# A change to a kernel

A Trainium2 kernel in raw Bass. Each change is traced through the code before it is run; then its result is given, and at the end why.

## The inputs

From the reference program:

~~~python
D_MODEL = 1024
BATCH = 1
SEQ = 512
DEPTH = 2
DEC_BATCH = 1
DEC_SEQ = 64
PAST_LEN = 512
CHUNK = 64
CONV_WIDTH = 3
D_CONV = D_MODEL
N_HEADS = 8
QK_NOPE = 128
QK_ROPE = 64
QK_DIM = QK_NOPE + QK_ROPE
V_DIM = D_MODEL // N_HEADS
Q_LORA = 384
KV_LORA = 256
D_FF = 4 * D_MODEL
ROPE_THETA = 10000.0
EPS = 1e-6
Q_BLOCK = 128
SM_SCALE = QK_DIM ** -0.5
NEG_INF = -1e30
OFF_C = D_CONV
OFF_X = 2 * D_CONV
OFF_Q = 3 * D_CONV
OFF_KV = OFF_Q + Q_LORA
OFF_PE = OFF_KV + KV_LORA
OFF_GA = OFF_PE + QK_ROPE
OFF_GB = OFF_GA + D_MODEL
D_IN = OFF_GB + D_MODEL
kernel_name = "hybrid_shortconv_mla_stream_step"
_drawn_inputs = setup_inputs
def setup_inputs(seed: int = 0) -> dict:
    key = jax.random.key(seed)
    ks = jax.random.split(key, 24)
    f32 = jnp.float32
    def nrm(k, shape, scale):
        return jax.random.normal(k, shape, f32) * scale
    def gain(k, n):
        return 1.0 + 0.05 * jax.random.normal(k, (DEPTH, n), f32)
    return {
        "x_prompt": nrm(ks[0], (BATCH, SEQ, D_MODEL), 1.0),
        "x_sample": nrm(ks[1], (DEC_BATCH, DEC_SEQ, D_MODEL), 1.0),
        "cache_ckv": nrm(ks[2], (DEPTH, DEC_BATCH, PAST_LEN, KV_LORA), 1.0),
        "cache_kpe": nrm(ks[3], (DEPTH, DEC_BATCH, PAST_LEN, QK_ROPE), 1.0),
        "state_conv": nrm(ks[4], (DEPTH, DEC_BATCH, CONV_WIDTH - 1, D_CONV), 1.0),
        "w_in": nrm(ks[5], (DEPTH, D_MODEL, D_IN), D_MODEL ** -0.5),
        "conv_w": nrm(ks[6], (DEPTH, CONV_WIDTH, D_CONV), CONV_WIDTH ** -0.5),
        "w_uq": nrm(ks[7], (DEPTH, Q_LORA, N_HEADS * QK_DIM), Q_LORA ** -0.5),
        "w_uk": nrm(ks[8], (DEPTH, KV_LORA, N_HEADS * QK_NOPE), KV_LORA ** -0.5),
        "w_uv": nrm(ks[9], (DEPTH, KV_LORA, N_HEADS * V_DIM), KV_LORA ** -0.5),
        "w_o": nrm(ks[10], (DEPTH, D_MODEL, D_MODEL), D_MODEL ** -0.5),
        "w1": nrm(ks[11], (DEPTH, D_MODEL, D_FF), D_MODEL ** -0.5),
        "w2": nrm(ks[12], (DEPTH, D_FF, D_MODEL), D_FF ** -0.5),
        "g_pre_mix": gain(ks[13], D_MODEL),
        "g_post_mix": gain(ks[14], D_MODEL),
        "g_pre_ffn": gain(ks[15], D_MODEL),
        "g_post_ffn": gain(ks[16], D_MODEL),
        "g_q": gain(ks[17], Q_LORA),
        "g_kv": gain(ks[18], KV_LORA),
    }
def setup_inputs(seed=0):
    import zlib
    import numpy as np
    out = dict(_drawn_inputs(seed))
    spreads = {}
    factors = {'g_q': 8.0}
    for name, (base, spread) in spreads.items():
        noise = np.random.default_rng([zlib.crc32(name.encode()), seed]).standard_normal(out[name].shape)
        drawn = base * np.exp(spread * noise) if base else spread * noise
        out[name] = __import__('jax').numpy.asarray(drawn.astype(out[name].dtype))
    for name, factor in factors.items():
        out[name] = (out[name] * factor).astype(out[name].dtype)
    return out
~~~

## The kernel

This version passes the check below. Parts that the changes do not touch are left out, as marked.

~~~python
from contextlib import ExitStack
import numpy as np
import concourse.bass as bass
from concourse import mybir
F32 = mybir.dt.float32
F32R = mybir.dt.float32r
ALU = mybir.AluOpType
ACT = mybir.ActivationFunctionType
AXX = mybir.AxisListType.X
P = 128
D = 1024
DEPTH = 2
NP_, NS_ = 512, 64
NT = NP_ + NS_
NH = 288
PAST = 512
HEADS = 8
QL, KL = 384, 256
NOPE, ROPE = 128, 64
QK = NOPE + ROPE
# ... lines 21 to 27 stand in the diff
KT = NP_ // P
GROUPS = DFF // 512
N_P1, N_HEAD, N_WO, N_GRP = 6, 5, 8, 4
NB = N_P1 + N_HEAD * HEADS + N_WO + 2 * N_GRP * GROUPS
SLOT_P1 = [4, 2, 5, 6, 3, 7]
SLOT_HD = [1, 2, 3, 0, 4]
# ... lines 34 to 68 left out
def r_p1(half, b):
    return P1_ORDER.index((half, b))
def r_hd(e, i, s):
# ... lines 72 to 83 stand in the diff
    return 0 if g < 2 else min(g - 1, STEPS - 1)
G_PRE, G_POST, G_FF, G_FPOST, G_Q, G_KV, G_CONV = 0, 8, 16, 24, 32, 35, 37
NG = 37 + 24
SWE, SWO = 1536, 1152
UQ, UK, UV, UKT, UPE = 0, 384, 640, 896, 1152
PO = [0, 128, 384, 768]
PTO = [0, 512, 896, 1152]
PCOLS = sum(P * (t + 1) for t in range(KT))
C_ID, C_ONE, C_EPS, C_GAIN = 0, P, 2 * P, 2 * P + 1 + NG
# ... lines 93 to 106 left out
def square_slots():
    slots, users = {}, {}
    for value, (name, half, k) in enumerate(ALL_SQ, 1):
        if k == 0:
            continue
        ring, n = ("latent", 2) if name in ("cq", "kv") else ("x", 4)
# ... lines 113 to 117 left out
def square(L, name, half, k):
    order = P1_SQ + MID_SQ + (TAIL_SQ if L < DEPTH - 1 else LAST_SQ)
    if L < 0:
        return FIRST_SQ.index((name, half, k)) + 1
    return KC + L * len(LAYER_SQ) + order.index((name, half, k)) + 1
def sum_at(L, name):
    return len(SUMS) * L + SUMS.index(name) + 1
def root(L, name):
    return len(ROOTS) * L + ROOTS.index(name) + 1
def latent_sum(L, name):
    return len(LATENT_SUMS) * L + LATENT_SUMS.index(name) + 1
# ... lines 129 to 131 left out
def bank(L, idx):
    return (L * RING + idx) % 4
class Plan:
    def __init__(self, nc, ctx):
        self.nc = nc
        self.memory()
        self.ring = ctx.enter_context(nc.psum_tensor("ring", [P, 4, 512], F32))
        self.att = ctx.enter_context(nc.psum_tensor("att", [P, 4 * 512], F32))
        def semaphore(name):
            return ctx.enter_context(nc.semaphore(name))
# ... lines 142 to 166 left out
        self.ring_full = semaphore("ring_full")
        self.ring_free = semaphore("ring_free")
        self.w2_full = semaphore("w2_full")
        self.w2_free = semaphore("w2_free")
        self.sum_full = semaphore("sum_full")
        self.ms_scaled = semaphore("ms_scaled")
        self.rx2_made = semaphore("rx2_made")
        self.squared = semaphore("squared")
        self.summed = semaphore("summed")
        self.rooted = semaphore("rooted")
# ... lines 177 to 182 stand in the diff
        self.key_swapped = semaphore("key_swapped")
        self.key_turned = semaphore("key_turned")
# ... lines 185 to 200 left out
        self.row_max = semaphore("row_max")
# ... lines 202 to 209 left out
        self.conv_first = semaphore("conv_first")
# ... lines 211 to 216 left out
        self.s_max = semaphore("s_max")
        self.s_exped = semaphore("s_exped")
# ... lines 219 to 235 left out
        self.dve_own = semaphore("dve_own")
# ... lines 237 to 240 left out
    def memory(self):
        start = (self.nc.sbuf_base + 31) // 32 * 32
        top = self.nc.sbuf_usable_end
        mark = [start]
        def put(name, shape, dt=F32):
            size = (4 * int(np.prod(shape[1:])) + 31) // 32 * 32
            at = mark[0]
            mark[0] = at + size
            assert mark[0] <= top, f"{name} ends {mark[0] - top} bytes past the end"
            return self.nc.alloc_sbuf_tensor_at(name, shape, dt, offset=at)
        def split(name, shape, raw=False):
            hi = put(name + "_hi", shape, F32R)
            at = mark[0]
            lo = put(name + "_lo", shape, F32R)
            if not raw:
                return hi, lo
            return hi, lo, self.nc.alloc_sbuf_tensor_at(name + "_raw", shape, F32, offset=at)
# ... lines 258 to 263 stand in the diff
        self.my = put("my", [P, KC, NT])
        self.sh, self.sl, self.sraw = split("small", [P, SWE], raw=True)
        self.wh, self.wl, self.wraw = split("w", [P, 5, 1024], raw=True)
        p1 = mark[0]
        self.qah, self.qal = split("q_abs", [P, CC, HEADS * NS_])
        self.qph, self.qpl = split("q_pe_sample", [ROPE, HEADS * NS_])
# ... lines 270 to 273 left out
        mark[0] = tables
        self.ss, self.sq = put("ss", [P, 2, NH]), put("sq", [P, 2, NH])
        mark[0] = shared
        self.cqh, self.cql = split("cqn", [P, QC, NT])
        self.kvh, self.kvl = split("ckv", [P, CC, NT])
# ... lines 279 to 287 left out
        self.mx, self.nmx = put("mx", [P, KT]), put("nmx", [P, KT])
        self.rs, self.ri = put("rs", [P, KT]), put("ri", [P, KT])
        self.gb, self.ga = put("gb", [P, NT]), put("ga", [P, NT])
        self.cv = put("cv", [P, NT + 2])
        self.u = put("u", [P, NT + 4])
# ... lines 293 to 300 stand in the diff
        self.kv = put("kv", [P, CC, NT])
        self.kpe = put("kpe", [P, NT])
        self.sq1 = put("sq1", [P, 2, NH])
        self.rope1_t, self.rope1_s = put("rope1_t", [P, NH]), put("rope1_s", [P, 2, NH])
        assert mark[0] <= tables
        mark[0] = shared
# ... lines 307 to 309 left out
        mark[0] = after_latents
        self.nah, self.nal, self.naraw = split("cache_n", [P, 5, KL], raw=True)
        self.ps = put("probs_s", [P, NT])
# ... lines 313 to 315 left out
        self.stat = put("stat_s", [P, 4])
        sample_end = mark[0]
        mark[0] = (top - 2 * 3 * 4096) // 32 * 32
        slots = mark[0]
        mark[0] = (slots - 4 * 2 * NH) // 32 * 32
        assert sample_end <= mark[0]
        self.sqx = put("sqx", [P, 2, NH])
        mark[0] = slots
        self.w8h, self.w8l, self.w8raw = split("w8", [P, 3, 1024], raw=True)
        mark[0] = shared
# ... lines 326 to 336 left out
    def gain(self, L, c):
        return self.const(C_GAIN + L * NG + c)
def full(L, idx):
    return L * RING + (idx + 1)
def may_fill(L, idx):
    return L * RING + (idx + 1)
def freed(L, idx):
    return L * RING + (idx + 5)
# ... lines 345 to 362 left out
def cols(s):
    return slice(NH * s, NH * (s + 1))
# ... lines 365 to 368 left out
class Own:
    def __init__(self, dve, sem, base):
        self.dve, self.sem, self.base, self.n = dve, sem, base, 0
    def step(self, ins):
        ins.then_inc(self.sem, 1)
        self.n += 1
    def wait(self, back=0):
        self.dve.wait_ge(self.sem, self.base + (self.n - back))
# ... lines 377 to 382 left out
        pl = Plan(nc, ctx)
# ... lines 384 to 389 left out
def loads(nc, block, pl, x_in, consts, tables, blocks, small, uv, cache_t, cache_n, cache_pe, x_out):
    @block.sync
    def _(sp):
# ... lines 393 to 409 left out
        for L in range(DEPTH):
            if L > 0:
                for b, j in ((0, 0), (1, 1), (2, 1), (3, 2), (4, 2), (5, 3)):
                    sp.wait_ge(pl.w2_full, w2_filled(L - 1, GROUPS - 1, 8 + 2 * j + 1))
                    slot_load(L, b, SLOT_P1[b])
                sp.wait_ge(pl.s_valued, L * 4)
# ... lines 416 to 422 stand in the diff
                sp.wait_ge(pl.ring_full, full(L, r_p1(1, b)))
                slot_load(L, n_head(0, i), SLOT_HD[i])
            for p in range(HEADS // 2):
                for e in range(2):
                    for i in range(N_HEAD):
                        if i == 2:
                            sp.wait_ge(pl.absorbed, L * HEADS + p * 2 + (e + 1))
# ... lines 430 to 435 left out
                        sp.wait_ge(pl.ring_full, p * 20 + full(L, r_hd(e, i, 1)))
# ... lines 437 to 511 left out
        for L in range(DEPTH):
# ... lines 513 to 515 left out
def scalar_engine(nc, block, pl, x_in, kv_out, kpe_out, conv_out):
    act = nc.scalar
    @block.scalar
    def _(eng):
        def weight_hi(L, n, s, use):
            eng.wait_ge(pl.slots[s], (L * SLOT_USES[s] + use) * 16)
            hi, _, raw = pl.slot(s)
# ... lines 523 to 527 left out
        def small_hi(L, j, n, more=0):
# ... lines 529 to 538 left out
        def norm_square(src, L, name, half, m):
            value = square(L, name, half, m)
            square_of(src, value, pl.sq_slot(SQ_SLOTS[value][0]) if m else None, pl.ss[:, half, :])
        def latent_square(src, L, name, half, k):
            value, part = square(L, name, half, k), 2 * (name == "kv") + half
            square_of(src, value, pl.sq1[:, SQ_SLOTS[value][0], :] if k else None, pl.ss1[:, part, :])
        def rooted(dst, src, width):
            act.activation(dst, src, ACT.Sqrt, scale=1.0 / width, bias=pl.const(C_EPS)).then_inc(pl.rooted, 1)
        def ring_root(dst, L, idx):
            eng.wait_ge(pl.ring_full, full(L, idx))
            rooted(dst, pl.ring[:, bank(L, idx), 0:NH], D)
# ... lines 550 to 559 stand in the diff
                eng.wait_ge(pl.x_new, new)
            else:
                eng.wait_ge(pl.x_landed[part], 16)
            apart()
            act.activation(pl.xh[:, m, cs], pl.x[:, m, cs], ACT.Copy, scale=col).then_inc(pl.x_hi, 1)
        def next_norm(L, name, m, half, col, new, part=None):
# ... lines 566 to 575 left out
        def first_hi(m):
            if m % 2 == 0:
                eng.wait_ge(pl.x_landed[m // 2], 16)
            act.activation(pl.xh[:, m, cols(0)], pl.x[:, m, cols(0)], ACT.Copy,
                           scale=pl.const(C_GAIN + G_PRE + m)).then_inc(pl.x_hi, 1)
# ... lines 581 to 588 left out
        p1_hi(0, 1)
        first_square(KC - 2)
        first_square(KC - 1)
# ... lines 592 to 604 stand in the diff
                src = pl.ring[:, bank(L, idx), 0:NH]
                kpe = pl.kpe[:, cols(half)]
                act.activation(kpe, src, ACT.Copy).then_inc(pl.ring_free, 1)
                eng.wait_ge(pl.ring_free, freed(L, idx))
                rope_halves(kpe, pl.rope1_s[:, half, :], pl.key_swapped)
            def key_hi(half):
                eng.wait_ge(pl.key_roped, 2 * L + half + 1)
                act.activation(pl.keh[:, cols(half)], pl.kpe[:, cols(half)], ACT.Copy).then_inc(pl.key_hi, 1)
            def pre_root(half, name):
                eng.wait_ge(pl.sum_full, sum_at(L, name))
                act.activation(pl.rx2[:, cols(half)], sum_tile(pl, name), ACT.Identity, scale=1.0 / D,
                               bias=pl.const(C_EPS)).then_inc(pl.rooted, 1)
# ... lines 617 to 627 stand in the diff
            def next_square(m):
                norm_square(pl.x[:, m, cols(0)], L - 1, "next", 0, m)
            p1_hi(L, 3)
            if L > 0:
                for m in range(5):
                    next_square(m)
                sum_root(pl.rx2[:, cols(1)], L - 1, "post_b")
# ... lines 635 to 648 stand in the diff
            pre_root(0, "pre_a")
            next_b(3)
            next_b(4)
            latent_out(4, 0)
            next_b(5)
# ... lines 654 to 676 stand in the diff
                        return L * (HEADS * per_head) + p * (2 * per_head) + (e * per_head + j + 1)
                    def ring_freed(i, half):
                        return p * 20 + freed(L, r_hd(e, i, half))
                    def next_weight(i):
# ... lines 681 to 683 left out
                        hi, _, raw = pl.slot(s)
                        act.activation(hi, raw, ACT.Copy).then_inc(pl.weights_hi, 1)
# ... lines 686 to 708 left out
                    if e == 0:
# ... lines 710 to 719 left out
                        for hh in range(2):
                            rows = slice(64 * hh, 64 * hh + 64)
# ... lines 722 to 726 left out
                    eng.wait_ge(pl.ring_free, ring_freed(1, 1))
                    act.activation(pl.ga[:, :], pl.ga[:, :], ACT.Tanh, scale=0.5).then_inc(pl.gated, 1)
# ... lines 729 to 731 left out
                    to = slice(p * 128 + 64 * e, p * 128 + 64 * (e + 1))
                    act.activation(pl.qah[:, :, to], pl.att[:, 1536:1664].rearrange("p (c q) -> p c q", c=2),
                                   ACT.Copy).then_inc(pl.abs_hi, 1)
# ... lines 735 to 741 stand in the diff
                    n = SWO if e == 0 else SWE
                    act.activation(pl.sh[:, 0:n], pl.sraw[:, 0:n], ACT.Copy).then_inc(pl.small_hi, 1)
                    for k, (src, at, n) in enumerate(TURNED):
                        eng.wait_ge(pl.turned, of_head(3, k))
                        act.activation(pl.pth[:, at:at + n], pl.att[:, src:src + n], ACT.Copy) \
                            .then_inc(pl.turned_hi, 1)
                    eng.wait_ge(pl.ring_free, ring_freed(3, 1))
# ... lines 749 to 751 left out
                    act.activation(pl.cv[:, :], pl.u[:, 0:NT + 2], ACT.Copy,
                                   scale=conv_weight(pl, L, p, e, 0)).then_inc(pl.conv_first, 1)
# ... lines 754 to 767 left out
            act.activation(pl.cth[:, :, :], pl.ctraw[:, :, :], ACT.Copy).then_inc(pl.cache_hi, 1)
            act.activation(pl.kch[:, :], pl.kcraw[:, :], ACT.Copy).then_inc(pl.cache_hi, 1)
            eng.wait_ge(pl.nat_landed, L * 16 + 16)
            act.activation(pl.nah[:, 0:4, :], pl.naraw[:, 0:4, :], ACT.Copy).then_inc(pl.cache_hi, 1)
            eng.wait_ge(pl.new_turned, L + 1)
            act.activation(pl.nah[0:NS_, 4, :], pl.att[0:NS_, 1536:1792], ACT.Copy).then_inc(pl.cache_hi, 1)
            eng.wait_ge(pl.ring_full, full(L, r_hd(HEADS - 1, 4, 1)))
            eng.wait_ge(pl.merged, L * HEADS + HEADS)
            for k in range(HEADS):
# ... lines 777 to 784 stand in the diff
                act.activation(pl.tsh[0:NS_, 4, :], pl.att[0:NS_, 576:704], ACT.Copy).then_inc(pl.s_thi, 1)
            def s_context_hi(t):
                eng.wait_ge(pl.s_context, L * 4 + t + 1)
                act.activation(pl.och[:, :, :], pl.att[:, 1664:1920].rearrange("p (c q) -> p c q", c=2), ACT.Copy) \
                    .then_inc(pl.s_chi, 1)
            def s_merged_hi(t):
                eng.wait_ge(pl.s_merged, L * 4 + t + 1)
                act.activation(pl.xh[:, 2 * t:2 * t + 2, NP_:NT], pl.my[:, 2 * t:2 * t + 2, NP_:NT], ACT.Copy,
                               scale=0.5).then_inc(pl.x_hi, 1)
            def wo_square(m):
                eng.wait_ge(pl.ring_free, freed(L, WO_A[m]))
                norm_square(pl.my[:, m, cols(0)], L, "wo", 0, m)
            def wo_out_b(m):
                eng.wait_ge(pl.ring_full, full(L, WO_B[m]))
# ... lines 799 to 942 left out
    at = SUM_AT[name]
# ... lines 944 to 946 left out
    at = (0, 128, 512, 1024)[t]
# ... lines 948 to 950 left out
def vector_engine(nc, block, pl):
    dve = nc.vector
    @block.vector
    def _(eng):
        def minus(out, a, hi):
            return dve.tensor_tensor(out, a, hi.bitcast(F32), ALU.subtract)
# ... lines 957 to 962 left out
        def x_split(L, m, half, pre, value):
            cs = cols(half)
# ... lines 965 to 968 left out
        def residual(own, half, post, pre, value, between=None):
            cs = cols(half)
# ... lines 971 to 982 left out
        def add(value, ss, sq):
# ... lines 984 to 989 left out
        def norm_add(L, name, half, m):
            value = square(L, name, half, m)
            add(value, pl.ss[:, half, :], pl.sq_slot(SQ_SLOTS[value][0]) if m else None)
        def latent_add(L, name, half, k):
            value, part = square(L, name, half, k), 2 * (name == "kv") + half
# ... lines 995 to 1006 left out
        own = Own(eng, pl.dve_own, 0)
        for L in range(DEPTH):
            def rx2_of(half, name):
# ... lines 1010 to 1039 stand in the diff
                minus(pl.kel[:, cs], pl.kpe[:, cs], pl.keh[:, cs]).then_inc(pl.key_lo, 1)
            def x_b(m):
                return x_part(L, X_NXB + m)
            def small_lo(value, n):
                eng.wait_ge(pl.small_hi, value)
                minus(pl.sl[:, 0:n], pl.sraw[:, 0:n], pl.sh[:, 0:n]).then_inc(pl.small_lo, 1)
# ... lines 1046 to 1053 left out
            def p1_between(m):
                if m == 0:
                    next_add(5)
                    next_add(6)
# ... lines 1058 to 1070 stand in the diff
                    pre_add(2)
                elif m == 6:
                    kv_add(0, 0)
# ... lines 1074 to 1082 left out
            if L > 0:
                for m in range(5):
                    next_add(m)
                eng.wait_ge(pl.rooted, root(L - 1, "post_b"))
                own.step(dve.reciprocal(pl.rx2[:, cols(1)], pl.rx2[:, cols(1)]))
                own.wait()
                residual(own, 1, lambda m: pl.gain(L - 1, G_FPOST + m), lambda m: pl.gain(L, G_PRE + m), x_b,
                         between=p1_between)
            else:
                for m in range(KC + 2):
                    if m >= 2:
                        x_split(L, m - 2, 1, pl.gain(L, G_PRE + m - 2), x_b(m - 2))
# ... lines 1095 to 1120 stand in the diff
                        return L * (HEADS * per_head) + p * (2 * per_head) + (e * per_head + j + 1)
                    def entry(i, half):
                        eng.wait_ge(pl.ring_full, p * 20 + full(L, r_hd(e, i, half)))
                        return pl.ring[:, bank(L, r_hd(e, i, half)), 0:NH]
                    def head_out(dst, i, half, factor):
                        src = entry(i, half)
                        dve.tensor_tensor(dst, src, factor[:, cols(half)], ALU.mult).then_inc(pl.ring_free, 1)
                    def own_ring(i, half):
                        eng.wait_ge(pl.ring_free, p * 20 + freed(L, r_hd(e, i, half)))
                    def next_weight(i):
                        n = n_head(e, 4) if i == 0 else n_head(e + 1, i - 1)
                        eng.wait_ge(pl.weights_hi, L * NB + p * 10 + (n + 1))
                        hi, lo, raw = pl.slot(SLOT_HD[4 if i == 0 else i - 1])
                        minus(lo, raw, hi).then_inc(pl.weights_lo, 1)
                    def proj_lo(j, lo, src, hi):
                        eng.wait_ge(pl.proj_hi, of_head(4, j))
                        minus(lo, src, hi).then_inc(pl.proj_lo, 1)
                    for half in range(2):
# ... lines 1139 to 1145 stand in the diff
                    head_out(pl.gb[:, cols(0)], 0, 0, pl.rx)
                    head_out(pl.gb[:, cols(1)], 0, 1, pl.rx)
                    next_weight(0)
# ... lines 1149 to 1153 left out
                    if e == 0:
                        for half in range(2):
                            cs, src = cols(half), pl.att[:, 512 * half:512 * half + NH]
# ... lines 1157 to 1166 left out
                            minus(pl.pel[:, cs], pl.rope_t[:, :], pl.peh[:, cs]).then_inc(pl.rope_lo, 1)
# ... lines 1168 to 1172 left out
                    dve.tensor_tensor(pl.qal[:, :, to], pl.att[:, 1536:1664].rearrange("p (c q) -> p c q", c=2),
                                      pl.qah[:, :, to].bitcast(F32), ALU.subtract).then_inc(pl.abs_lo, 1)
                    for t in range(KT):
                        eng.wait_ge(pl.scored, of_head(4, max(t, 1)))
                        own.step(dve.memset(score_tile(pl, t)[0:CH, P * (t + 1) - CH:P * (t + 1)], NEG))
                    for t in range(KT):
# ... lines 1179 to 1185 stand in the diff
                    own.wait()
                    for t in range(KT):
                        tile = pl.probs[:, PO[t]:PO[t] + P * (t + 1)]
                        dve.tensor_scalar(tile, tile, pl.ri[:, t:t + 1], None, ALU.mult).then_inc(pl.normed, 1)
                    head_out(pl.cv[:, cols(1)], 2, 1, pl.rx2)
# ... lines 1191 to 1197 left out
                    minus(pl.sl[:, 0:n], pl.sraw[:, 0:n], pl.sh[:, 0:n]).then_inc(pl.small_lo, 1)
# ... lines 1199 to 1259 left out
            def cache_lo(i, lo, src, hi):
                eng.wait_ge(pl.cache_hi, L * 4 + i + 1)
                minus(lo, src, hi).then_inc(pl.cache_lo, 1)
# ... lines 1263 to 1266 left out
            cache_lo(3, pl.nal[0:NS_, 4, :], pl.att[0:NS_, 1536:1792], pl.nah[0:NS_, 4, :])
            for k in range(HEADS):
                merged_lo(x_part(L, X_WOB + k), k, slice(NH, NP_))
            def s_max(t):
# ... lines 1271 to 1277 stand in the diff
                own.wait()
                dve.tensor_scalar(pl.ps[:, :], pl.ps[:, :], pl.stat[:, 3:4], None, ALU.mult).then_inc(pl.s_normed, 1)
            def s_turned_lo(t):
                eng.wait_ge(pl.s_thi, L * 4 + t + 1)
                minus(pl.tsl[:, 0:4, :], pl.att[:, 1024:1536].rearrange("p (k q) -> p k q", k=4), pl.tsh[:, 0:4, :])
                minus(pl.tsl[0:NS_, 4, :], pl.att[0:NS_, 576:704], pl.tsh[0:NS_, 4, :]).then_inc(pl.s_tlo, 1)
# ... lines 1284 to 1487 left out
def tensor_engine(nc, block, pl):
    pe = nc.tensor
    ones, ident = pl.const(C_ONE, P), pl.const(C_ID, P)
    att = pl.att
# ... lines 1492 to 1500 left out
    ALL = slice(0, P)
    @block.tensor
    def _(eng):
        def norm_sum(L, idx, half, value):
            eng.wait_ge(pl.ring_free, may_fill(L, idx))
            eng.wait_ge(pl.summed, value + 2)
            pe.matmul(pl.ring[:, bank(L, idx), 0:NH], ones, pl.ss[:, half, :], start=True, stop=True) \
                .then_inc(pl.ring_full, 1)
# ... lines 1509 to 1514 stand in the diff
        for L in range(DEPTH):
            def block_half(at, idx, s, half, weight=None, x_ready=None, k0=0, k1=KC):
                if k0 == 0:
                    eng.wait_ge(pl.ring_free, at + may_fill(L, idx))
                if weight is not None:
                    eng.wait_ge(pl.weights_lo, weight)
                hi, lo, _ = pl.slot(s)
                out = pl.ring[:, bank(L, idx), 0:NH]
                for k in range(k0, k1):
# ... lines 1524 to 1526 left out
                    last = mm3(pe, out, (hi[:, w], lo[:, w]), rows_of(xs, ALL, k, cols(half)), k == 0, k == KC - 1)
                if k1 == KC:
                    last.then_inc(pl.ring_full, 1)
            def blocks_together(half, todo, x_ready, after=None):
                def part(idx, s, k0, k1):
                    hi, lo, _ = pl.slot(s)
                    for k in range(k0, k1):
                        w = slice(k * P, (k + 1) * P)
                        last = mm3(pe, pl.ring[:, bank(L, idx), 0:NH], (hi[:, w], lo[:, w]),
# ... lines 1536 to 1546 left out
                for idx, s in todo:
                    part(idx, s, KC - 2, KC).then_inc(pl.ring_full, 1)
            def latent_block(half, b):
                weight = lo_made(L, b) if half == 0 else None
                ready = (lambda k: L * 52 + k + 1) if (half, b) == (0, 0) else None
                block_half(0, r_p1(half, b), SLOT_P1[b], half, weight, ready)
            latent_block(0, 0)
            if L > 0:
                post_sum_b(L - 1)
            for b in range(1, 4):
                latent_block(0, b)
# ... lines 1558 to 1574 stand in the diff
                    def of_head(per_head, j):
                        return L * (HEADS * per_head) + p * (2 * per_head) + (e * per_head + j + 1)
# ... lines 1577 to 1580 left out
                    def small_w(at, c):
                        return rows_of(small, ALL, slice(at + c * P, at + (c + 1) * P))
                    def query(at, half):
                        out = att[:, 512 * half:512 * half + NH]
                        for k in range(QC):
                            last = mm3(pe, out, small_w(at, k), rows_of(cqn, ALL, k, cols(half)), k == 0, k == QC - 1)
# ... lines 1587 to 1596 stand in the diff
                                   c == 0, c == CC - 1)
                    last.then_inc(pl.projected, 1)
                    for kt in range(KT):
                        keys = slice(P * kt, P * (kt + 1))
                        for c in range(CC):
                            last = mm3(pe, att[:, 1536 + P * kt:1536 + P * (kt + 1)], rows_of(ckv, ALL, c, keys),
                                       small_w(UV, c), c == 0, c == CC - 1)
                    last.then_inc(pl.projected, 1)
# ... lines 1605 to 1613 left out
                    for c in range(CC):
                        last = mm3(pe, att[:, 1536 + 64 * c:1536 + 64 * (c + 1)], small_w(UKT, c),
# ... lines 1616 to 1626 left out
                    for j, at in enumerate((1536, 0, 512, 768)):
                        for t in range(j, KT):
                            to = at + P * (t - j)
                            last = pe.transpose(att[:, to:to + P], pl.probs[:, PO[t] + P * j:PO[t] + P * (j + 1)], ident)
# ... lines 1631 to 1634 left out
                    for j in range(KT):
                        n = NP_ - P * j
                        last = mm3(pe, att[:, 1024 + P * j:1536], rows_of(v, ALL, slice(P * j, P * (j + 1))),
# ... lines 1638 to 1807 left out
    for L in range(DEPTH):
        at = C_GAIN + L * NG
# ... lines 1810 to 1829 left out
    for L in range(DEPTH):
# ... lines 1831 to 1847 left out
    for L in range(DEPTH):
# ... lines 1849 to 1879 left out
    kv = r["kv_out"].transpose(0, 3, 2, 1).reshape(DEPTH, 1, NT, KL)
# ... lines 1881 to 1884 left out
~~~

## The check

Each version is built for the chip and then run in the instruction-level simulator with its race detector on. The run must end, and the outputs must be finite and agree with the reference within bounds. A version can fail by a data race, a semaphore race, a deadlock, NaN or inf, wrong values, a read of memory that it has not written, or a refusal by the build. The simulator fills memory that was never written with NaN and refuses most reads of bytes that still belong to an earlier tile. The race detector takes semaphore waits and drains, with what follows from them, as order. Queue order serves between TensorE's matmuls and transposes, except in the row-tile case below; on another engine it does not order a compute instruction's write after an earlier compute instruction's read, whatever the distance. It also counts as data races, when nothing orders them, two engines on one PSUM bank and 32-partition quadrant, reads included; two matmuls from different row tiles of one tiling mode into one bank and quadrant; and two Pool instructions in which different Q7 cores both read or both write the same 16 partitions, the cores being counted from each operand's start partition. A wait on an engine's compute instruction covers its earlier compute instructions. Most reads of SBUF or PSUM bytes last written under another tensor's name are refused, padding included.

## Change 1, to the kernel above

~~~diff
--- before.py
+++ after.py
@@ -21,7 +21,6 @@
 DFF = 4 * D
 CH = 64
 EPS = 1e-6
-SCALE = float(QK) ** -0.5
 NEG = -1e30
 KC = D // P
 QC, CC = QL // P, KL // P
@@ -72,12 +71,14 @@
     return HD0 + 10 * e + 2 * i + s
 def r_w1(g, s, j):
     return (FF_A0, FF_B0)[s][j] if g == 0 else (FF_A1, FF_B1)[s][j] if g == 1 else R4 + 8 * (g - 2) + 4 * s + j
-SUM_AT = {"pre_a": 512, "cq_a": 1536, "kv_a": 1024, "pre_b": 0, "cq_b": 512, "kv_b": 1024,
+SUM_AT = {"pre_a": 512, "kv_a": 1024, "pre_b": 0, "kv_b": 1536,
           "wo_a": 1024, "wo_b": 0, "ff_a": 512, "ff_b": 1024, "post_b": 0}
 SUMS = list(SUM_AT)
-LATENT_SUMS = ["cq_a", "kv_a", "cq_b", "kv_b"]
-ROOTS = ["pre_a", "cq_a", "kv_a", "pre_b", "cq_b", "rx_a", "kv_b", "rx_b", "wo_a", "wo_b", "ff_a", "ff_b",
+LATENT_SUMS = ["kv_a", "kv_b"]
+ROOTS = ["pre_a", "kv_a", "pre_b", "rx_a", "kv_b", "rows", "rx_b", "wo_a", "wo_b", "ff_a", "ff_b",
          "post_a", "post_b"]
+ROWS = KT + 1
+ROW_C, ROW_X = 900, 900 + ROWS
 STEPS = GROUPS - 2
 W2N = 16 * STEPS
 def w2_step(g):
@@ -177,6 +178,9 @@
         self.x_hi = semaphore("x_hi")
         self.x_lo = semaphore("x_lo")
         self.x_new = semaphore("x_new")
+        self.query_hi = semaphore("query_hi")
+        self.row_sum = semaphore("row_sum")
+        self.rows_made = semaphore("rows_made")
         self.latent_f = semaphore("latent_f")
         self.latent_hi = semaphore("latent_hi")
         self.latent_lo = semaphore("latent_lo")
@@ -258,6 +262,7 @@
         self.x = put("x", [P, KC, NT])
         self.consts = put("consts", [P, N_CONST])
         self.rx, self.rx2 = put("rx", [P, NT]), put("rx2", [P, NT])
+        self.rows = put("rows", [P, ROWS])
         self.conv_tail = put("conv_tail", [P, KC, 4])
         self.kv_sample = put("kv_sample", [P, CC, NS_])
         self.xh, self.xl = split("xs", [P, KC, NT])
@@ -293,8 +298,8 @@
         self.ybt = put("ybt", [P, NP_])
         self.rope_t, self.rope_s = put("rope_t", [P, NH]), put("rope_s", [P, NH])
         mark[0] = after_latents
-        self.cq = put("cq", [P, QC, NT])
-        self.rk = put("rk", [P, 2, NT])
+        mark[0] += 4 * QC * NT
+        self.rk = put("rk", [P, NT])
         self.ss1 = put("ss1", [P, 4, NH])
         assert mark[0] <= probs
         mark[0] = p1
@@ -416,7 +421,7 @@
             sp.dma_start(pl.sraw[:, :], small[L * 5][:, 0:SWE]).then_inc(pl.small_landed, 16)
             slot_load(L, n_head(0, 0), SLOT_HD[0])
             slot_load(L, n_head(0, 3), SLOT_HD[3])
-            sp.wait_ge(pl.sum_full, sum_at(L, "pre_b"))
+            sp.wait_ge(pl.row_sum, 2 * L + 1)
             sp.dma_start(pl.cos[:, :], tables[0]).then_inc(pl.tables_landed, 16)
             sp.dma_start(pl.sin[:, :], tables[1]).then_inc(pl.tables_landed, 16)
             for i, b in ((1, 1), (2, 4), (4, 0)):
@@ -550,10 +555,10 @@
         def sum_root(dst, L, name):
             eng.wait_ge(pl.sum_full, sum_at(L, name))
             rooted(dst, sum_tile(pl, name), D)
-        def latent_root(L, name, j, half):
+        def latent_root(L, name, half):
             eng.wait_ge(pl.ms_scaled, latent_sum(L, name))
-            rk = pl.rk[:, j, cols(half)]
-            rooted(rk, rk, (QL, KL)[j])
+            rk = pl.rk[:, cols(half)]
+            act.activation(rk, rk, ACT.Sqrt, scale=1.0 / KL).then_inc(pl.rooted, 1)
         def next_hi(m, half, col, new, part=None):
             cs = cols(half)
             if part is None:
@@ -592,13 +597,20 @@
         p1_hi(0, 2)
         for L in range(DEPTH):
             def latent_out(b, half):
+                idx, k = r_p1(half, b), b - QC
+                eng.wait_ge(pl.ring_full, full(L, idx))
+                src = pl.ring[:, bank(L, idx), 0:NH]
+                latent_square(src, L, "kv", half, k)
+                if k == 0:
+                    eng.wait_ge(pl.ring_free, freed(L, r_p1(half, QC - 1)))
+                act.activation(pl.kv[:, k, cols(half)], src, ACT.Copy).then_inc(pl.ring_free, 1)
+            def query_out(b, half):
                 idx = r_p1(half, b)
                 eng.wait_ge(pl.ring_full, full(L, idx))
                 src = pl.ring[:, bank(L, idx), 0:NH]
-                name, k = ("cq", b) if b < QC else ("kv", b - QC)
-                dst = (pl.cq if b < QC else pl.kv)[:, k, cols(half)]
-                latent_square(src, L, name, half, k)
-                act.activation(dst, src, ACT.Copy).then_inc(pl.ring_free, 1)
+                latent_square(src, L, "cq", half, b)
+                act.activation(pl.cqh[:, b, cols(half)], src, ACT.Copy, scale=pl.gain(L, G_Q + b)) \
+                    .then_inc(pl.query_hi, 1)
             def key_out(half):
                 idx = r_p1(half, 5)
                 eng.wait_ge(pl.ring_full, full(L, idx))
@@ -617,11 +629,14 @@
             def rx_root(half):
                 eng.wait_ge(pl.rx2_made, 2 * L + half + 1)
                 act.activation(pl.rx[:, cols(half)], pl.rx2[:, cols(half)], ACT.Sqrt).then_inc(pl.rooted, 1)
-            def latent_hi(at, j, half, n):
-                src, hi = ((pl.cq, pl.cqh), (pl.kv, pl.kvh))[j]
-                for b in range(n):
-                    eng.wait_ge(pl.latent_f, L * 10 + at + b + 1)
-                    act.activation(hi[:, b, cols(half)], src[:, b, cols(half)], ACT.Copy).then_inc(pl.latent_hi, 1)
+            def rows_root():
+                eng.wait_ge(pl.rows_made, 2 * L + 1)
+                act.activation(pl.rows[:, :], pl.rows[:, :], ACT.Sqrt, scale=float(QK)).then_inc(pl.rooted, 1)
+            def latent_hi(half):
+                for b in range(CC):
+                    eng.wait_ge(pl.latent_f, L * 4 + 2 * half + b + 1)
+                    act.activation(pl.kvh[:, b, cols(half)], pl.kv[:, b, cols(half)], ACT.Copy) \
+                        .then_inc(pl.latent_hi, 1)
             def next_b(m):
                 new = x_new(L - 1, "post_b", m) if L > 0 else 0
                 next_norm(L, "pre", m, 1, pl.gain(L, G_PRE + m), new, None if L > 0 else 4 + m // 2)
@@ -635,14 +650,14 @@
                 for m in range(5, KC):
                     next_square(m)
                 p1_hi(L, 4)
-                latent_out(0, 0)
+                query_out(0, 0)
             else:
-                latent_out(0, 0)
+                query_out(0, 0)
                 p1_hi(L, 4)
             p1_hi(L, 5)
-            latent_out(1, 0)
+            query_out(1, 0)
             next_b(0)
-            latent_out(2, 0)
+            query_out(2, 0)
             next_b(1)
             next_b(2)
             latent_out(3, 0)
@@ -654,23 +669,21 @@
             next_b(6)
             key_out(0)
             next_b(7)
-            latent_root(L, "cq_a", 0, 0)
-            latent_hi(0, 0, 0, QC)
-            latent_root(L, "kv_a", 1, 0)
+            latent_root(L, "kv_a", 0)
             head_hi(L, 0)
             small_hi(L, 0, SWE)
-            for b in range(4):
-                latent_out(b, 1)
+            for b in range(QC):
+                query_out(b, 1)
+            latent_out(3, 1)
             pre_root(1, "pre_b")
-            latent_hi(QC, 1, 0, CC)
+            latent_hi(0)
+            rx_root(0)
             latent_out(4, 1)
-            latent_root(L, "cq_b", 0, 1)
-            rx_root(0)
             head_hi(L, 1)
-            latent_hi(QC + CC, 0, 1, QC)
             key_out(1)
-            latent_root(L, "kv_b", 1, 1)
-            latent_hi(2 * QC + CC, 1, 1, CC)
+            latent_root(L, "kv_b", 1)
+            rows_root()
+            latent_hi(1)
             for p in range(HEADS // 2):
                 for e in range(2):
                     def of_head(per_head, j):
@@ -735,7 +748,7 @@
                     eng.wait_ge(pl.row_max, of_head(1, 0))
                     for t in range(KT):
                         act.activation(pl.probs[:, PO[t]:PO[t] + P * (t + 1)], score_tile(pl, t), ACT.Exp,
-                                       scale=SCALE, bias=pl.nmx[:, t:t + 1], accum_out=pl.rs[:, t:t + 1]) \
+                                       scale=pl.rows[:, t:t + 1], bias=pl.nmx[:, t:t + 1], accum_out=pl.rs[:, t:t + 1]) \
                             .then_inc(pl.exped, 1)
                     next_weight(2)
                     eng.wait_ge(pl.small_landed, L * 160 + p * 32 + 16 * (e + 2))
@@ -777,8 +790,8 @@
                 act.activation(pl.xh[:, k, NH:NP_], pl.my[:, k, NH:NP_], ACT.Copy, scale=0.5).then_inc(pl.x_hi, 1)
             def s_exp(t):
                 eng.wait_ge(pl.s_max, L * 4 + t + 1)
-                act.activation(pl.ps[:, :], pl.att[:, 0:NT], ACT.Exp, scale=SCALE, bias=pl.stat[:, 1:2],
-                               accum_out=pl.stat[:, 2:3]).then_inc(pl.s_exped, 1)
+                act.activation(pl.ps[:, :], pl.att[:, 0:NT], ACT.Exp, scale=pl.rows[:, KT:ROWS],
+                               bias=pl.stat[:, 1:2], accum_out=pl.stat[:, 2:3]).then_inc(pl.s_exped, 1)
             def s_turned_hi(t):
                 eng.wait_ge(pl.s_turned, L * 4 + t + 1)
                 act.activation(pl.tsh[:, 0:4, :], pl.att[:, 1024:1536].rearrange("p (k q) -> p k q", k=4), ACT.Copy)
@@ -1010,30 +1023,44 @@
                 dst = pl.rx2[:, cols(half)]
                 eng.wait_ge(pl.rooted, root(L, name))
                 dve.reciprocal(dst, dst).then_inc(pl.rx2_made, 1)
-            def latent_scale(name, pre, j, half):
+            def latent_scale(name, pre, half):
                 cs = cols(half)
                 eng.wait_ge(pl.rooted, root(L, pre))
                 eng.wait_ge(pl.sum_full, sum_at(L, name))
-                dve.scalar_tensor_tensor(out=pl.rk[:, j, cs], in0=pl.rx2[:, cs], scalar=EPS * (QL, KL)[j],
+                dve.scalar_tensor_tensor(out=pl.rk[:, cs], in0=pl.rx2[:, cs], scalar=EPS * KL,
                                          in1=sum_tile(pl, name), op0=ALU.mult, op1=ALU.add) \
                     .then_inc(pl.ms_scaled, 1)
-            def latent_norm(name, j, half):
+            def latent_norm(name, half):
                 cs = cols(half)
-                src, n, g = ((pl.cq, QC, G_Q), (pl.kv, CC, G_KV))[j]
                 eng.wait_ge(pl.rooted, root(L, name))
-                own.step(dve.reciprocal(pl.rk[:, j, cs], pl.rk[:, j, cs]))
+                own.step(dve.reciprocal(pl.rk[:, cs], pl.rk[:, cs]))
                 own.wait()
-                for b in range(n):
-                    eng.wait_ge(pl.ring_free, freed(L, r_p1(half, b + QC * j)))
-                    dve.scalar_tensor_tensor(out=src[:, b, cs], in0=src[:, b, cs], scalar=pl.gain(L, g + b),
-                                             in1=pl.rk[:, j, cs], op0=ALU.mult, op1=ALU.mult) \
+                for b in range(CC):
+                    eng.wait_ge(pl.ring_free, freed(L, r_p1(half, b + QC)))
+                    dve.scalar_tensor_tensor(out=pl.kv[:, b, cs], in0=pl.kv[:, b, cs], scalar=pl.gain(L, G_KV + b),
+                                             in1=pl.rk[:, cs], op0=ALU.mult, op1=ALU.mult) \
                         .then_inc(pl.latent_f, 1)
-            def latent_lo(at, j, half):
-                src, hi, lo, n = ((pl.cq, pl.cqh, pl.cql, QC), (pl.kv, pl.kvh, pl.kvl, CC))[j]
+            def latent_lo(half):
                 cs = cols(half)
-                for b in range(n):
-                    eng.wait_ge(pl.latent_hi, L * 10 + at + b + 1)
-                    minus(lo[:, b, cs], src[:, b, cs], hi[:, b, cs]).then_inc(pl.latent_lo, 1)
+                for b in range(CC):
+                    eng.wait_ge(pl.latent_hi, L * 4 + 2 * half + b + 1)
+                    minus(pl.kvl[:, b, cs], pl.kv[:, b, cs], pl.kvh[:, b, cs]).then_inc(pl.latent_lo, 1)
+            def query_lo(b, half):
+                cs, idx = cols(half), r_p1(half, b)
+                eng.wait_ge(pl.query_hi, L * 6 + 3 * half + b + 1)
+                dve.scalar_tensor_tensor(out=pl.cql[:, b, cs], in0=pl.ring[:, bank(L, idx), 0:NH],
+                                         scalar=pl.gain(L, G_Q + b), in1=pl.cqh[:, b, cs].bitcast(F32),
+                                         op0=ALU.mult, op1=ALU.subtract).then_inc(pl.ring_free, 1)
+            def rows_of_squares():
+                eng.wait_ge(pl.row_sum, 2 * L + 2)
+                own.step(dve.tensor_scalar(pl.rows[:, :], pl.att[:, ROW_X:ROW_X + ROWS], EPS / D, EPS * EPS,
+                                           ALU.mult, ALU.add))
+                own.wait()
+                dve.scalar_tensor_tensor(out=pl.rows[:, :], in0=pl.att[:, ROW_C:ROW_C + ROWS], scalar=1.0 / QL,
+                                         in1=pl.rows[:, :], op0=ALU.mult, op1=ALU.add).then_inc(pl.rows_made, 1)
+            def rows_inverted():
+                eng.wait_ge(pl.rooted, root(L, "rows"))
+                dve.reciprocal(pl.rows[:, :], pl.rows[:, :]).then_inc(pl.rows_made, 1)
             def key_lo(half):
                 cs = cols(half)
                 eng.wait_ge(pl.key_hi, 2 * L + half + 1)
@@ -1058,13 +1085,16 @@
                     next_add(7)
                 elif m == 1:
                     p1_lo(L, 4)
+                    query_lo(0, 0)
                 elif m == 2:
                     cq_add(0, 0)
                     p1_lo(L, 5)
+                    query_lo(1, 0)
                 elif m == 3:
                     cq_add(0, 1)
                     pre_add(0)
                 elif m == 4:
+                    query_lo(2, 0)
                     cq_add(0, 2)
                     pre_add(1)
                 elif m == 5:
@@ -1095,26 +1125,24 @@
                     if m >= 1:
                         p1_between(m)
             pre_add(7)
-            latent_scale("cq_a", "pre_a", 0, 0)
-            latent_norm("cq_a", 0, 0)
-            latent_scale("kv_a", "pre_a", 1, 0)
-            latent_lo(0, 0, 0)
-            latent_norm("kv_a", 1, 0)
+            latent_scale("kv_a", "pre_a", 0)
+            rx2_of(0, "pre_a")
+            latent_norm("kv_a", 0)
             weight_lo(L, n_head(0, 0), SLOT_HD[0])
             small_lo(L * 10 + 1, SWE)
             for k in range(QC):
+                query_lo(k, 1)
                 cq_add(1, k)
             kv_add(1, 0)
-            latent_lo(QC, 1, 0)
+            latent_lo(0)
             kv_add(1, 1)
-            latent_scale("cq_b", "pre_b", 0, 1)
-            rx2_of(0, "pre_a")
-            latent_norm("cq_b", 0, 1)
-            latent_scale("kv_b", "pre_b", 1, 1)
-            latent_lo(QC + CC, 0, 1)
-            latent_norm("kv_b", 1, 1)
+            rows_of_squares()
+            latent_scale("kv_b", "pre_b", 1)
+            rx2_of(1, "pre_b")
+            latent_norm("kv_b", 1)
+            rows_inverted()
             weight_lo(L, n_head(0, 1), SLOT_HD[1])
-            latent_lo(2 * QC + CC, 1, 1)
+            latent_lo(1)
             for p in range(HEADS // 2):
                 for e in range(2):
                     def of_head(per_head, j):
@@ -1139,7 +1167,6 @@
                         proj_lo(half, pl.ql[:, cols(half)], pl.att[:, 512 * half:512 * half + NH],
                                 pl.qh[:, cols(half)])
                     if p == 0 and e == 0:
-                        rx2_of(1, "pre_b")
                         weight_lo(L, n_head(0, 2), SLOT_HD[2])
                         weight_lo(L, n_head(0, 3), SLOT_HD[3])
                         eng.wait_ge(pl.rooted, root(L, "rx_b"))
@@ -1179,7 +1206,10 @@
                         own.wait(back=KT - 1)
                         own.step(dve.tensor_reduce(pl.mx[:, t:t + 1], score_tile(pl, t), AXX, ALU.max))
                     own.wait()
-                    dve.tensor_scalar(pl.nmx[:, :], pl.mx[:, :], -SCALE, None, ALU.mult).then_inc(pl.row_max, 1)
+                    if p == 0 and e == 0:
+                        eng.wait_ge(pl.rows_made, 2 * L + 2)
+                    dve.scalar_tensor_tensor(out=pl.nmx[:, :], in0=pl.mx[:, :], scalar=-1.0, in1=pl.rows[:, 0:KT],
+                                             op0=ALU.mult, op1=ALU.mult).then_inc(pl.row_max, 1)
                     head_out(pl.cv[:, cols(0)], 2, 0, pl.rx2)
                     eng.wait_ge(pl.exped, of_head(4, KT - 1))
                     own.step(dve.reciprocal(pl.ri[:, :], pl.rs[:, :]))
@@ -1271,7 +1301,8 @@
                 eng.wait_ge(pl.s_scored, L * 4 + t + 1)
                 own.step(dve.tensor_reduce(pl.stat[:, 0:1], pl.att[:, 0:NT], AXX, ALU.max))
                 own.wait()
-                dve.tensor_scalar(pl.stat[:, 1:2], pl.stat[:, 0:1], -SCALE, None, ALU.mult).then_inc(pl.s_max, 1)
+                dve.scalar_tensor_tensor(out=pl.stat[:, 1:2], in0=pl.stat[:, 0:1], scalar=-1.0,
+                                         in1=pl.rows[:, KT:ROWS], op0=ALU.mult, op1=ALU.mult).then_inc(pl.s_max, 1)
             def s_normed(t):
                 eng.wait_ge(pl.s_exped, L * 4 + t + 1)
                 own.step(dve.reciprocal(pl.stat[:, 3:4], pl.stat[:, 2:3]))
@@ -1509,6 +1540,14 @@
         def att_sum(name, ss, value):
             eng.wait_ge(pl.summed, value + 2)
             pe.matmul(sum_tile(pl, name), ones, ss, start=True, stop=True).then_inc(pl.sum_full, 1)
+        def row_sums(at, squares, value):
+            eng.wait_ge(pl.summed, value + 2)
+            tokens = squares.rearrange("p a b -> p (a b)")
+            for t in range(KT):
+                pe.matmul(att[:, at + t:at + t + 1], tokens[:, P * t:P * (t + 1)], ones[:, 0:1], start=True, stop=True)
+            for rows in (slice(0, NS_), slice(NS_, P)):
+                last = pe.matmul(att[rows, at + KT:at + ROWS], tokens[:, NP_:NT], ones[:, 0:1], start=True, stop=True)
+            last.then_inc(pl.row_sum, 1)
         def post_sum_b(L):
             eng.wait_ge(pl.w2_free, w2_freed(L, GROUPS - 1, 15))
             att_sum("post_b", pl.ss[:, 1, :], square(L, "post", 1, KC - 1))
@@ -1558,17 +1597,15 @@
             att_sum("pre_a", pl.ss[:, 0, :], square(L - 1, "next", 0, KC - 1))
             latent_block(0, 4)
             latent_block(0, 5)
-            att_sum("cq_a", pl.ss1[:, 0, :], square(L, "cq", 0, QC - 1))
             blocks_together(1, [(r_p1(1, b), SLOT_P1[b]) for b in range(4)], lambda k: x_part(L, X_NXB + k),
                             after=lambda: att_sum("kv_a", pl.ss1[:, 2, :], square(L, "kv", 0, CC - 1)))
             if L > 0:
                 eng.wait_ge(pl.rooted, root(L - 1, "post_b"))
             att_sum("pre_b", pl.ss[:, 1, :], square(L, "pre", 1, KC - 1))
+            row_sums(ROW_X, pl.ss[:, :, :], square(L, "pre", 1, KC - 1))
             latent_block(1, 4)
-            eng.wait_ge(pl.rooted, root(L, "pre_a"))
-            att_sum("cq_b", pl.ss1[:, 1, :], square(L, "cq", 1, QC - 1))
             latent_block(1, 5)
-            eng.wait_ge(pl.ms_scaled, latent_sum(L, "kv_a"))
+            row_sums(ROW_C, pl.ss1[:, 0:2, :], square(L, "cq", 1, QC - 1))
             att_sum("kv_b", pl.ss1[:, 3, :], square(L, "kv", 1, CC - 1))
             for p in range(HEADS // 2):
                 for e in range(2):
@@ -1587,10 +1624,13 @@
                         last.then_inc(pl.projected, 1)
                     head_block(0)
                     eng.wait_ge(pl.small_lo, L * 10 + p * 2 + (e + 1))
-                    eng.wait_ge(pl.latent_lo, L * 10 + QC)
+                    if p == 0 and e == 0:
+                        eng.wait_ge(pl.rooted, root(L, "pre_b"))
+                        eng.wait_ge(pl.ring_free, freed(L, r_p1(1, QC - 1)))
                     query(UQ, 0)
-                    eng.wait_ge(pl.latent_lo, L * 10 + 2 * (QC + CC))
                     query(UQ, 1)
+                    if p == 0 and e == 0:
+                        eng.wait_ge(pl.latent_lo, L * 4 + 4)
                     eng.wait_ge(pl.pv_read, L * HEADS + p * 2 + (e + 1))
                     for c in range(CC):
                         last = mm3(pe, att[:, 1024:1536], small_w(UK, c), rows_of(ckv, ALL, c, slice(0, NP_)),
~~~

### Trace

**Step 1. Inventory.**
- Constants: `SCALE` goes. `SUM_AT` loses the cq sums and moves "kv_b" to 1536. `LATENT_SUMS` and `ROOTS` change, with "rows" between "kv_b" and "rx_b". `ROW_C` = 900, `ROW_X` = 905.
- Semaphores `query_hi`, `row_sum`, `rows_made` are added.
- Memory: `rows` [P,5] is added, `cq` becomes a gap of the same size, and `rk` is halved.
- Sync: the table load waits on `row_sum` instead of `sum_full`.
- ScalarE: `latent_root` drops its bias, `query_out` writes `cqh` directly, `rows_root` is new, `latent_hi` handles kv only, the phase is reordered, and both Exp calls take `rows` as scale.
- VectorE: `latent_scale`, `latent_norm` and `latent_lo` handle kv only. `query_lo`, `rows_of_squares` and `rows_inverted` are new. `rx2_of(0)` and `rx2_of(1)` move, and the maxima are scaled by `rows`.
- TensorE: `row_sums` is new, two att sums and two waits go, and the waits before `query` change.

**Step 2. Is the algebra the same?** The raw latent c lacks the pre-norm factor. Normalising gives c / sqrt(mean c² + EPS·(mean x² + EPS)). `rows_of_squares` forms X·EPS/D + EPS² + C/QL. `rows_root` multiplies by QK and takes the root, and `rows_inverted` inverts. That equals the old SCALE times the norm factor. It is positive and constant along a score row, so the max commutes with it, and rope is linear. Values agree.

**Step 3. Layout of the row sums.** For t = 0, tokens 0–127 are stationary and `ones[:, 0:1]` moves, so column 900 or 905 receives one sum per partition. t = 3 covers tokens 384–511. The last two matmuls put tokens 512–575 on partitions 0–63 and 64–127, which suits sample tiles of two heads by 64 tokens. Every output is a single `start=True` matmul, so a cleared zero region costs no accumulation. Columns 900–909 lie in att bank 1, beyond pre_a's 512–799. `ss` and `ss1` slices flatten to 576 contiguous columns. Operands are legal: SBUF inputs, fp32 PSUM output.

**Step 4. May ROW_X write bank 1 while pre_a is still read there?** The explicit wait on root "pre_a" is gone. `row_sums(ROW_X, ...)` waits for `summed` at the square ("pre", 1, 7). On ScalarE that square belongs to `next_b(7)`, queued behind `pre_root(0, "pre_a")`, the reader. The helper's body is left out, but the square cannot be made before `next_b(7)`. The `summed` wait therefore covers the read.

**Step 5. Mixed increments of `ring_free`.** VectorE frees blocks 0–2 of a half, ScalarE frees 3–5. `latent_out(3, half)` with k = 0 waits for `freed(L, r_p1(half, QC - 1))`, so ScalarE's increment follows VectorE's third. In half 1, `query_lo(0, 1)` waits `query_hi` at 6L+4, an instruction after `key_out(0)` on ScalarE. The count stays ordered.

The new wait in `latent_out(3, 0)` needs `query_lo(2, 0)` at m == 4. In layer 0, m = 4 first runs `x_split(2)`, whose `next_b(2)` precedes `latent_out(3, 0)`, so it proceeds. For layer 1 the body of `residual` is left out, so its lag cannot be read.

**Step 6. Root counts.** ScalarE issues pre_a, kv_a, pre_b, rx_a, kv_b, rows in the order of `ROOTS`. rx_b follows in the head section. The numbering fits. The `latent_lo` target 4L+4 matches two blocks in two halves.

**Step 7. Moved `rx2_of`, first half.** VectorE now queues:
`latent_scale("kv_a", "pre_a", 0)`
`rx2_of(0, "pre_a")`
The first has `in0=pl.rx2[:, cs]`, columns 0–287. The second waits `root(L, "pre_a")` and runs `dve.reciprocal(dst, dst)` on the same columns.

Does any wait put the write after the read? The `rooted` value for pre_a was already awaited by `latent_scale` itself, and it comes from a ScalarE instruction before the read. Nothing waits on `ms_scaled` on VectorE between the two, and `own.wait()` comes only inside the later `latent_norm`. The check does not accept VectorE queue order for a write after an earlier read.

In the old code `latent_norm("kv_a", 1, 0)` stood between them. Its wait on root "kv_a" came from a ScalarE instruction that had waited on `ms_scaled` for "kv_a", so that read was covered. For "cq_b" the read was of the other half's columns. The new order loses this cover, so the pair is unordered in layer 0 already.

**Step 8. Same pair, second half.** `latent_scale("kv_b", "pre_b", 1)` reads columns 288–575 of `rx2`, and `rx2_of(1, "pre_b")` immediately overwrites them after a wait on root "pre_b", which was met before the read. Again unordered. Formerly this reciprocal sat in the first head, after `latent_norm("kv_b", 1, 1)`.

**Step 9. Bank 1 again: `rows_of_squares` against `query(UQ, 1)`.** VectorE reads `att[:, 905:910]` and `att[:, 900:905]` once `row_sum` reaches 2L+2. TensorE then issues the kv_b sum, `head_block(0)`, `query(UQ, 0)` and `query(UQ, 1)`, the last writing `att[:, 512:800]` in the same bank and all quadrants.

Its waits are `small_lo` at L*10+1, root "pre_b" and `freed(L, r_p1(1, QC - 1))`. Those come from VectorE's `small_lo`, ScalarE's `pre_root(1, ...)` and `query_lo(2, 1)`, all ahead of `rows_of_squares`. The kv_b sum waits for `kv_add(1, 1)`, also ahead. The first wait that would cover the reads, `latent_lo` at 4L+4, now stands after `query(UQ, 1)`. Lines 1577–1580, which seem to hold `head_block`, are left out, but the waits of `block_half` are ring and weight counts made before the row reads. The PSUM page in the Trainium skill says colliding different-engine accesses to one bank and quadrant raise an error and are not arbitrated, at disjoint columns too.

**Step 10. Remaining places.** The table load overwrites the region of `ss` after `row_sum` 2L+1, behind the last TensorE reads of `ss` in this phase. `rows` is written before its readers: `nmx` waits `rows_made` at 2L+2, and Exp follows through `row_max`. kv_b's bank 3 is next written after `latent_lo` 4L+4, which is behind `latent_scale`. What shares `cqh`'s bytes in the previous layer is left out.

**Step 11. Weighing.** Two independent ordering losses appear in layer 0. The first met is the VectorE overwrite of `rx2` directly behind its read, on every schedule. The bank 1 overlap follows. Both are data races, and neither rests on values, which agree. The possible layer-1 lag problem cannot be judged and would come later. The forecast is a data race.

Verdict before the run: it fails with a data race (chance of passing: 5 in 100).

### Result

The version failed with a data race.

~~~text
PsumBankConflict: PSUM bank conflict (core 0): PE WRITE(att) and the earlier DVE READ(att) both use PSUM bank 5, partitions 0-31, and nothing orders them: the earlier instruction is DVE instruction #59 and engine PE is only synchronized with DVE instructions through #57.
Prior Instruction I-3208 : DVE TensorScalarPtr wait:S[dve_own]>=2 out=[dt.float32@rows_53_set:[[5, 128], [1, 5]]] in=[dt.float32@att_set+900:[[2048, 128], [1, 5]], 0.0026041666666666665, dt.float32@rows_53_set:[[5, 128], [1, 5]]] op0=AluOpType.mult reverse0=False op1=AluOpType.add reverse1=False apply_transpose=False is_tensor_scalar_addr=False is_scalar_tensor_tensor=True is_tensor_tensor_scan=False negate_second_output=False  update:S[rows_made]++1
Current Instruction I-7697 :  PE Matmult out=[dt.float32@att_set+512:[[2048, 128], [1, 288]]] in=[dt.float32r@cqn_hi_74_set+288:[[1728, 128], [1, 288]], dt.float32r@small_lo_60_set:[[1536, 128], [1, 128]]] start_tensor_calc=True stop_tensor_calc=False tile_size=(128, 128) tile_position=(0, 0) 
~~~

## Trying a fix

Step 9 found this: DVE #59, I-3208, reads `att` from column 900; I-7697 writes columns 512–799 in bank 5, synchronized only through #57. `query(UQ, 1)` lacks a wait on `rows_made`. Both `rx2_of` calls, steps 7 and 8, lack cover likewise and move behind `latent_norm`.

~~~diff
--- before.py
+++ after.py
@@ -1127,6 +1127,6 @@
             pre_add(7)
             latent_scale("kv_a", "pre_a", 0)
+            latent_norm("kv_a", 0)
             rx2_of(0, "pre_a")
-            latent_norm("kv_a", 0)
             weight_lo(L, n_head(0, 0), SLOT_HD[0])
             small_lo(L * 10 + 1, SWE)
@@ -1139,6 +1139,6 @@
             rows_of_squares()
             latent_scale("kv_b", "pre_b", 1)
+            latent_norm("kv_b", 1)
             rx2_of(1, "pre_b")
-            latent_norm("kv_b", 1)
             rows_inverted()
             weight_lo(L, n_head(0, 1), SLOT_HD[1])
@@ -1628,4 +1628,5 @@
                         eng.wait_ge(pl.rooted, root(L, "pre_b"))
                         eng.wait_ge(pl.ring_free, freed(L, r_p1(1, QC - 1)))
+                        eng.wait_ge(pl.rows_made, 2 * L + 1)
                     query(UQ, 0)
                     query(UQ, 1)
~~~

`rows_made` at 2L+1 follows both PSUM reads, and both row sums precede the new wait on TensorE, so no cycle arises. Each moved reciprocal follows a root that waited for `ms_scaled`, which covers the read of `rx2`; `rx2_made` keeps its order. No space changes. The main risks are the lag of `residual` in layer 1 and what shares `cqh`'s bytes, both in left-out lines. Chance of passing: 70 in 100.

The patched version passed the check.

The run confirms that `rows_made` at 2L+1, with the two moves, passes; the patched version was not run on a chip. The wait cures the bank 5 fault and gives up `query(UQ, 1)` running before the row reads end. It stands before `query(UQ, 0)` and so holds that back in the first head too, although `query(UQ, 0)` writes `att[:, 0:288]`, in another bank; placed between the two queries it would order the same reads. "Both `rx2_of` calls, steps 7 and 8, lack cover likewise" is not confirmed: the first pair stands ahead of VectorE's #59 unreported, and neither move was tested alone. By the printed order, moving the `latent_lo` wait back before `query(UQ, 1)` would also cover the row reads; that was not run.

## Why change 1 failed

The deciding rule, in the check and the PSUM page, is that two engines need an order on one bank and quadrant even at disjoint columns. The kernel before the change waited for `latent_lo` at `L * 10 + 2 * (QC + CC)` before `query(UQ, 1)`, behind its cq_b read of that bank. The PSUM page says the hardware does not arbitrate, so an overlap on a chip would harm.

The trace in hindsight. Step 9 found the reported pair, but the trace ranked another cause first. Step 11, "The first met is the VectorE overwrite of `rx2`", is false: the first report is the bank 5 conflict. Its read comes after step 7's pair in VectorE's order, and that pair drew no report, which the printed lines do not explain. Step 7's "so the pair is unordered in layer 0 already" and step 11's "Both are data races" are therefore not borne out for it.

Step 8's adjacent form is not settled: it stands after `rows_of_squares`, and the patched version separates it. The patched version's run ends, which closes step 5's layer 1 doubt, resting on left-out lines, in the simulator.

To carry over. When a PSUM result shares a bank and quadrant with other columns, and a wait is moved or removed, list the accesses that another engine makes there, reads included and whatever their columns, and find for each the order that separates it from the write and the last read of the result.
